# A change to a kernel

A Trainium2 kernel in Tile. Each change is traced through the code before it is run; then its result is given, and at the end why.

## The inputs

From the reference program:

~~~python
D_MODEL = 1024
BATCH = 1
SEQ = 1024
DEPTH = 1
D_FF = 2816
HEAD_DIM = 64
NSA_HEADS = 8
NSA_KV_GROUPS = 2
NSA_HPG = NSA_HEADS // NSA_KV_GROUPS
CMP_BLOCK = 32
CMP_STRIDE = 16
CMP_HIDDEN = 256
SEL_BLOCK = 64
SEL_TOP_N = 16
SEL_Q_BLOCK = 64
WINDOW = 512
WIN_Q_BLOCK = 128
FOX_HEADS = 8
FOX_Q_BLOCK = 128
MEM_LEN = 256
MEM_HEADS = 4
MEM_HEAD_DIM = D_MODEL // MEM_HEADS
NUM_BUCKETS = 32
MAX_DISTANCE = 128
RMS_EPS = 1e-6
NEG_INF = -1e30
FORCE_BONUS = 1e4
NSA_Q = NSA_HEADS * HEAD_DIM
NSA_KV = NSA_KV_GROUPS * HEAD_DIM
FOX_W = FOX_HEADS * HEAD_DIM
IN_SPLITS = (NSA_Q, NSA_KV, NSA_KV, NSA_KV, NSA_KV, NSA_KV, NSA_KV, 3 * NSA_HEADS,
             FOX_W, FOX_W, FOX_W, FOX_HEADS, D_MODEL, D_MODEL)
IN_WIDTH = NSA_Q + 6 * NSA_KV + 3 * NSA_HEADS + 3 * FOX_W + FOX_HEADS + 2 * D_MODEL
kernel_name = 'hybrid_nsa_fox_macaron'
~~~

The reference program's inputs, by name, type and shape:

~~~text
x: float32 [1, 1024, 1024]
mem: float32 [1, 256, 1024]
rel_bias_table: float32 [32, 8]
ffn1_norm: float32 [1, 1024]
ffn1_w_gate: float32 [1, 1024, 2816]
ffn1_w_up: float32 [1, 1024, 2816]
ffn1_w_down: float32 [1, 2816, 1024]
mix_norm: float32 [1, 1024]
mix_w_in: float32 [1, 1024, 4896]
mix_b_forget: float32 [1, 8]
cmp_pos_k: float32 [1, 32, 64]
cmp_pos_v: float32 [1, 32, 64]
cmp_k_w1: float32 [1, 2048, 256]
cmp_k_w2: float32 [1, 256, 64]
cmp_v_w1: float32 [1, 2048, 256]
cmp_v_w2: float32 [1, 256, 64]
w_up_nsa: float32 [1, 512, 1024]
w_up_fox: float32 [1, 512, 1024]
mix_w_out: float32 [1, 1024, 1024]
mem_q_norm: float32 [1, 1024]
mem_kv_norm: float32 [1, 1024]
mem_w_q: float32 [1, 1024, 1024]
mem_w_kv: float32 [1, 1024, 2048]
mem_w_o: float32 [1, 1024, 1024]
ffn2_norm: float32 [1, 1024]
ffn2_w_gate: float32 [1, 1024, 2816]
ffn2_w_up: float32 [1, 1024, 2816]
ffn2_w_down: float32 [1, 2816, 1024]
final_norm: float32 [1024]
~~~

## The kernel

This version passes the check below. Parts that the changes do not touch are left out, as marked.

~~~python
import math
from contextlib import ExitStack
import numpy as np
import concourse.bass as bass
import concourse.tile as tile
from concourse import mybir
from concourse.masks import make_identity
F32 = mybir.dt.float32
F32R = mybir.dt.float32r
BF16 = mybir.dt.bfloat16
AF = mybir.ActivationFunctionType
ALU = mybir.AluOpType
AX = mybir.AxisListType.X
PSUM = bass.MemoryType.PSUM
DRAM = bass.MemoryType.DRAM
P = 128
S = 1024
D = 1024
NT = S // P
KC = D // P
DFF = 2816
NFF = DFF // P
EPS = 1e-6
NEG = -1e30
_NORMS = ["ffn1_norm", "mix_norm", "mem_q_norm", "mem_kv_norm", "ffn2_norm", "final_norm"]
_OFF = dict(qn=0, kc=512, vc=640, ks=768, vs=896, kw=1024, vw=1152, g=1280, qf=1304, kf=1816,
            vf=2328, f=2840, ga=2848, gb=3872)
VW = 288
RVL = 384
def _pack(a):
    units, index = [], {}
    def add(key, u):
        u = u.reshape(P, -1)
        if u.shape[1] < 1024:
            u = np.concatenate([u, np.zeros((P, 1024 - u.shape[1]), np.float32)], 1)
        index[key] = len(units)
        units.append(u)
    def col(key, w, c0, n=P):
        add(key, w[:, c0:c0 + n].reshape(-1, P, n).transpose(1, 0, 2))
    def ffn(n):
        for c in range(NFF):
            col(("g" + n, c), a[f"ffn{n}_w_gate"][0], c * P)
            col(("u" + n, c), a[f"ffn{n}_w_up"][0], c * P)
            add(("d" + n, c), a[f"ffn{n}_w_down"][0][c * P:(c + 1) * P])
# ... lines 45 to 79 left out
def _bucket(n):
    nf = np.maximum(n, 1).astype(np.float32)
    large = 16 + (np.log(nf / np.float32(16)) / np.float32(math.log(8.0)) * np.float32(16)).astype(np.int32)
    return np.where(n < 16, n, np.minimum(large, 31))
def _constants():
    p, c = np.arange(P)[:, None], np.arange(P)[None, :]
    tri = np.where(c > p, -NEG, 0.0)
    win = np.where(c <= p, -NEG, 0.0)
    upper = np.where(p <= c, 1.0, 0.0)
    row = np.where(p >= 31, 1.0, 0.0)
    cst = np.concatenate([tri, win, upper, row], 1).astype(np.float32)
    dist = 255 - np.arange(RVL)
    hot = (np.arange(32)[:, None] == _bucket(dist)[None, :]) & (dist >= 0)[None, :]
    neg = np.broadcast_to(np.where(dist < 0, -NEG, 0.0), (8, RVL))
    return cst, hot.astype(np.float32), np.ascontiguousarray(neg, np.float32)
# ... lines 95 to 110 left out
class Filler:
    def __init__(self, blk, hT, mx, pp, gates):
        self.blk, self.hT, self.mx, self.pp = blk, hT, mx, pp
        self.gates, self.todo, self.cur = list(gates), [], None
        self.units = 0
        self.ready = {}
        self.stretch, self.extra = 1.1, 300.0
    def add(self, key, evac):
        self.todo.append((key, evac))
    def weight(self, key):
        if key not in self.ready:
            self.ready[key] = self.blk.weight(key)
        return self.ready[key]
    def upcoming(self):
        keys = [k for k, _ in self.todo] + self.gates
        return keys[0] if keys else None
    def chunk(self, key, evac):
        w = self.weight(key)
        del self.ready[key]
        for hf in range(2):
            ps = self.pp.tile([P, 512], F32, name="pj", tag="mm", bufs=1)
            for k in range(KC):
                if hf == 0 and k == 3 and self.upcoming():
                    self.weight(self.upcoming())
                for a, b in ((0, 0), (0, 1), (1, 0)):
                    self.blk.nc.tensor.matmul(ps, w[a][:, k * P:(k + 1) * P], self.hT[hf][b][:, k, :],
                                              start=k == 0 and a == b == 0, stop=k == KC - 1 and a == 1)
                    yield 216
            r = evac(hf, ps)
            yield None
            if r is not None:
                for _ in r:
                    yield None
    def gate_evac(self, key):
        name, c = key
        nc = self.blk.nc
        def evac(hf, ps):
            t = self.mx.tile([P, 512], F32, name="tg", tag="tg", bufs=1)
            nc.scalar.activation(t, ps, AF.Tanh, scale=0.5)
            nc.gpsimd.dma_start(self.blk.gd[name][c, :, hf * 512:hf * 512 + 512], t)
        return evac
    def begin(self, gates=True):
        if self.todo:
            key, evac = self.todo.pop(0)
        elif self.gates and gates:
            key = self.gates.pop(0)
            evac = self.gate_evac(key)
        else:
            return False
        self.cur = self.chunk(key, evac)
        return True
    def share(self, x, y, z):
        dve = act = pe = 0.0
        rows = lambda g: [n * P for n in g["nb"]]
        if x:
            for n in rows(x):
                dve += 1.04 * n + 70 + (200 if x["mask"] is not None else 0) + (135 if x["cmp"] else 0)
                pe += 2 * max(n, 256) / 2.4 + (110 if x["cmp"] else 0)
        if y:
            for n, on in zip(rows(y), y["on_act"]):
                act += 0.83 * n + 190 + (330 if y["cmp"] else 0)
                dve += 145 + (100 if y["cmp"] else 0)
                if on:
                    act += 0.83 * n + 150
                else:
                    dve += 0.52 * n + 65
        if z:
            for b0, n, k in z["banks"]:
                act += 0.83 * 256 * n + 55
                dve += 1.04 * 256 * n + 70
                pe += n * 428
            if z["last"]:
                dve += 400
                act += 264
        return max(0.0, max(dve, act) * self.stretch + self.extra - pe)
    def __call__(self, ns, gates=True):
        while ns > 0:
            if self.cur is None and not self.begin(gates):
                return
            try:
                v = next(self.cur)
            except StopIteration:
                self.cur = None
                continue
            if v is None:
                return
            ns -= v
    def finish(self, gates=False):
        while self.cur is not None or self.todo or (gates and self.gates):
            self(1e9, gates)
class Block:
    def __init__(self, ctx, tc, io, index, upto=99):
        self.ctx, self.tc, self.nc, self.io, self.index = ctx, tc, tc.nc, io, index
        self.upto = upto
        pool = lambda name, bufs, **k: ctx.enter_context(tc.tile_pool(name=name, bufs=bufs, **k))
        nc = self.nc
        self.const = pool("const", 1)
        self.ident = self.const.tile([P, P], F32, name="ident")
        make_identity(nc, self.ident)
        self.mhalf = self.const.tile([P, 1], F32, name="mhalf")
        nc.vector.memset(self.mhalf, -0.5)
        cst = self.const.tile([P, 3 * P + 1], F32, name="cst")
# ... lines 213 to 215 left out
        self.zeros = self.const.tile([P, P], F32, name="zeros")
        nc.vector.memset(self.zeros, 0.0)
        self.ones = self.const.tile([P, P], F32, name="ones")
        nc.vector.memset(self.ones, 1.0)
        self.wp = pool("wp", 3)
        self.hp = pool("hp", 2)
        self.dr = pool("dr", 1, space=DRAM)
    def weight(self, key, pool=None):
        nc = self.nc
        pool = pool or self.wp
        raw = self.wp.tile([P, 1024], F32, name="wraw", bufs=2)
        nc.sync.dma_start(raw, self.io["w"][self.index[key]])
        hi = pool.tile([P, 1024], F32R, name="whi")
        nc.scalar.copy(hi, raw)
        lo = pool.tile([P, 1024], F32R, name="wlo")
        nc.vector.tensor_sub(lo, raw, hi.bitcast(F32))
        return hi, lo
    def mm3(self, out, a, b, first, last):
        mm = self.nc.tensor.matmul
        mm(out, a[0], b[0], start=first, stop=False)
        mm(out, a[0], b[1], start=False, stop=False)
        mm(out, a[1], b[0], start=False, stop=last)
    def gain(self, name, pool):
        g = pool.tile([P, D], F32, name="gain", tag="gain", bufs=1)
        j = _NORMS.index(name)
        self.nc.gpsimd.dma_start(g, self.io["gains"][j:j + 1, :].to_broadcast([P, D]))
        return g
    def rms(self, x, g, out):
        nc = self.nc
        junk = self.sm.tile([P, D], BF16, name="junk", bufs=1)
        ss = self.sm.tile([P, 1], F32, name="ss")
        nc.scalar.activation(junk, x, AF.Square, scale=1.0 / math.sqrt(D), accum_out=ss)
        v = self.sm.tile([P, 1], F32, name="var")
        nc.gpsimd.tensor_scalar_add(v, ss, EPS)
        r = self.sm.tile([P, 1], F32, name="rstd")
        nc.gpsimd.tensor_tensor(r, v, self.mhalf, op=ALU.pow)
        nc.vector.scalar_tensor_tensor(out, x, r, g, op0=ALU.mult, op1=ALU.mult)
    def norm_T(self, x, g, hT, off, pp, tag):
        nc = self.nc
        xn = self.sm.tile([P, D], F32, name="xn", bufs=2)
        self.rms(x, g, xn)
        for j in range(KC // 4):
            ps = pp.tile([P, 4, P], F32, name="psT", tag=tag)
            for q in range(4):
                k = 4 * j + q
                self.tr(ps[:, q, :], xn[:, k * P:(k + 1) * P])
            hi = hT[0][:, 4 * j:4 * j + 4, off:off + P]
            nc.scalar.copy(hi, ps)
            nc.vector.tensor_sub(hT[1][:, 4 * j:4 * j + 4, off:off + P], ps, hi.bitcast(F32))
    def new_hT(self):
        return [[self.hp.tile([P, KC, 512], F32R, name=f"hT{s}") for s in ("hi", "lo")] for _ in range(2)]
    def tr(self, out, src):
        k = src.shape[0]
        self.nc.tensor.transpose(out, src, self.ident[0:k, 0:k])
    def proj_T(self, key, hT, pp, evac, tag="mm", bufs=None):
        w = self.weight(key)
        for hf in range(len(hT)):
            n = hT[hf][0].shape[2]
            ps = pp.tile([P, n], F32, name="pj", tag=tag, bufs=bufs)
            for k in range(KC):
                self.mm3(ps, [z[:, k * P:(k + 1) * P] for z in w], [z[:, k, :] for z in hT[hf]],
                         k == 0, k == KC - 1)
            evac(hf, ps)
    def split(self, src, hi, lo):
        self.nc.scalar.copy(hi, src)
        self.nc.vector.tensor_sub(lo, src, hi.bitcast(F32))
    def ffn(self, n, x, hT, done):
        nc, tc = self.nc, self.tc
        with tc.tile_pool(name="ffn" + n, bufs=3) as fp, \
                tc.tile_pool(name="ffnd" + n, bufs=2) as dp, \
                tc.tile_pool(name="ffnps" + n, bufs=4, space=PSUM) as pp:
            def up(c, ws, g, hf):
                pg = pp.tile([P, 512], F32, name="pg", tag="mm")
                pu = pp.tile([P, 512], F32, name="pu", tag="mm")
# ... lines 290 to 293 left out
                sil = fp.tile([P, 512], F32, name="sil")
                nc.scalar.activation(sil, pg, AF.Silu)
                gu = fp.tile([P, 512], F32, name="gu")
# ... lines 297 to 299 left out
            def down(t, gs, wd):
                for ch in range(2):
                    po = pp.tile([P, 512], F32, name="po", tag="acc")
                    for q in range(len(gs)):
                        self.mm3(po, [z[:, t * P:(t + 1) * P] for z in gs[q]],
                                 [z[:, ch * 512:ch * 512 + 512] for z in wd[q]],
                                 q == 0, q == len(gs) - 1)
                    xs = x[t][:, ch * 512:ch * 512 + 512]
                    nc.vector.scalar_tensor_tensor(xs, po, 0.5, xs, op0=ALU.mult, op1=ALU.add)
            for c0 in range(0, NFF, 2):
                group = (c0, c0 + 1)
                gs = [[fp.tile([P, S], F32R, name=f"g{s}", bufs=4) for s in ("hi", "lo")] for _ in group]
                if c0 + 2 < NFF:
# ... lines 313 to 317 left out
                    for t in range(NT):
                        down(t, gs, wd)
                else:
                    wd = None
                    for hf in range(2):
                        for c, g in zip(group, gs):
# ... lines 324 to 328 left out
    def memory_kv(self, load_x):
        nc, tc, io = self.nc, self.tc, self.io
        self.kd = self.dr.tile([8, P, 2, 256], F32, name="kd")
        self.vd = self.dr.tile([2, 2, P, 2, 512], F32, name="vd")
        with tc.tile_pool(name="mkv", bufs=2) as mp, tc.tile_pool(name="mkvps", bufs=4, space=PSUM) as pp:
            g = self.gain("mem_kv_norm", mp)
            mT = [mp.tile([P, KC, 256], F32R, name=f"mT{s}", bufs=1) for s in ("hi", "lo")]
            for t in range(2):
                m = mp.tile([P, D], F32, name="m")
                nc.sync.dma_start(m, io["mem"][t])
                self.norm_T(m, g, mT, t * P, pp, "T")
            for c in range(8):
                load_x(c)
                def evac(hf, ps):
                    kt = mp.tile([P, 2, 256], F32R, name="kt")
                    self.split(ps, kt[:, 0, :], kt[:, 1, :])
                    nc.gpsimd.dma_start(self.kd[c], kt.bitcast(F32))
                self.proj_T(("mk", c), [mT], pp, evac)
            for ch in range(2):
                pv = [pp.tile([P, 512], F32, name="pv", tag="mm") for _ in range(2)]
# ... lines 349 to 355 left out
                for t in range(2):
                    vt = mp.tile([P, 2, 512], F32R, name="vt")
                    self.split(pv[t], vt[:, 0, :], vt[:, 1, :])
                    nc.gpsimd.dma_start(self.vd[ch, t], vt.bitcast(F32))
    def compress(self, hT, mx):
        nc, tc, io = self.nc, self.tc, self.io
        kcc = [mx.tile([P, 64], F32, name=f"kcc_{g}") for g in range(2)]
        vcs = [mx.tile([64, P], F32R, name=f"vcs_{g}") for g in range(2)]
        with tc.tile_pool(name="cmp", bufs=1) as cp, tc.tile_pool(name="cmpps", bufs=1, space=PSUM) as pp:
            self.bias_rows(cp, pp)
            blocks = []
            for which in "kv":
                kc = cp.tile([P, 2, S], F32, name="kcraw", bufs=2)
                nc.vector.memset(kc[64:P, :, S - 1:S], 0.0)
                def evac(hf, ps):
                    for g in range(2):
                        src = ps[64 * g:64 * g + 64, :]
                        nc.scalar.copy(kc[0:64, g, hf * 512:hf * 512 + 512], src)
                        if hf == 0:
                            nc.scalar.copy(kc[64:P, g, 0:511], src[:, 1:512])
                        else:
                            nc.scalar.copy(kc[64:P, g, 511:1023], src)
                self.proj_T((which + "c", 0), hT, pp, evac, bufs=5)
                blocks.append(kc)
            for wi, which in enumerate("kv"):
                kc = blocks[wi]
                pos = cp.tile([P, 16], F32, name="pos", bufs=2)
                nc.gpsimd.dma_start(pos, io["pos"][wi])
                w2r = cp.tile([P, 2, 64], F32, name="w2r", bufs=2)
                nc.gpsimd.dma_start(w2r, io["w2"][wi])
                w2 = [cp.tile([P, 2, 64], F32R, name=f"w2{s}", bufs=2) for s in ("hi", "lo")]
                self.split(w2r, *w2)
                flat = cp.tile([P, 16, 2, 64], F32, name="flat")
# ... lines 389 to 395 left out
                fl = [cp.tile([P, 16, P], F32R, name=f"flat{s}") for s in ("hi", "lo")]
                self.split(flat.rearrange("p a g n -> p a (g n)"), *fl)
                ph = pp.tile([P, 256], F32, name="ph", tag="c", bufs=2)
# ... lines 399 to 404 left out
                v = cp.tile([P, 256], F32, name="gv")
                nc.scalar.copy(v, ph)
                u = cp.tile([P, 256], F32, name="gu")
# ... lines 408 to 412 left out
                pt = pp.tile([P, 2, P], F32, name="pt", tag="c", bufs=2)
                for q in range(2):
                    self.tr(pt[:, q, :], u[:, q * P:(q + 1) * P])
                ht = [cp.tile([P, 2, P], F32R, name=f"ht{s}") for s in ("hi", "lo")]
                nc.scalar.activation(ht[0], pt, AF.Copy, scale=0.5)
                nc.vector.scalar_tensor_tensor(ht[1], pt, 0.5, ht[0].bitcast(F32), op0=ALU.mult, op1=ALU.subtract)
                if which == "k":
                    po = pp.tile([64, P], F32, name="pk", tag="c", bufs=2)
# ... lines 421 to 426 left out
                else:
                    for g in range(2):
                        po = pp.tile([64, 64], F32, name="pvc", tag="c", bufs=2)
# ... lines 430 to 434 left out
        return kcc, vcs
    def gates(self, name, hT, tp, pp, chunks, tag="mm", bufs=None):
        nc = self.nc
        for c in chunks:
            def evac(hf, ps):
                t = tp.tile([P, 512], F32, name="tg", tag="tg", bufs=1)
                nc.scalar.activation(t, ps, AF.Tanh, scale=0.5)
                nc.gpsimd.dma_start(self.gd[name][c, :, hf * 512:hf * 512 + 512], t)
            self.proj_T((name, c), hT, pp, evac, tag, bufs)
    def bias_rows(self, mx, pp):
        nc, io = self.nc, self.io
        hot = mx.tile([32, RVL], F32, name="hot")
        nc.gpsimd.dma_start(hot, io["hot"])
        neg = mx.tile([8, RVL], F32, name="neg")
        nc.gpsimd.dma_start(neg, io["neg"])
        tb = mx.tile([32, 8], F32, name="tb")
        nc.gpsimd.dma_start(tb, io["tbl"])
        last = mx.tile([32, 8], F32, name="last")
        nc.gpsimd.dma_start(last, io["tbl"][31:32, :].to_broadcast([32, 8]))
        nc.vector.tensor_sub(tb, last, tb)
        ps = pp.tile([8, RVL], F32, name="pr", tag="c", bufs=2)
        nc.tensor.matmul(ps, tb, hot, start=True, stop=True)
        nc.vector.tensor_add(neg, ps, neg)
        row = self.dr.tile([1, 8 * RVL], F32, name="rvrow")
        nc.gpsimd.dma_start(row.rearrange("o (h u) -> (o h) u", u=RVL), neg)
        self.rv = self.dr.tile([P, 8 * RVL], F32, name="rv")
        nc.gpsimd.dma_start(self.rv, row.to_broadcast([P, 8 * RVL]))
    def bias_tile(self, c, mx):
        nc = self.nc
        bs = [mx.tile([P, S], F32, name="bias", tag="b", bufs=2) for _ in range(2)]
        e = mx.tile([P, 2, P], F32, name="be", bufs=1)
        nc.gpsimd.memset(e[:, :, 0:47], 0.0)
        nc.gpsimd.memset(e[:, :, 63:128], -NEG)
        for h, b in enumerate(bs):
            nc.gpsimd.memset(b[:, 0:768], 0.0)
            at = (2 * c + h) * RVL + 127
            src = self.rv[0:1, at:at + 1]
            nc.gpsimd.dma_start(b[:, 768:], bass.AP(tensor=src.tensor, offset=src.offset,
                                                    ap=[[8 * RVL - 1, P], [1, 256]]))
            nc.gpsimd.tensor_copy(e[:, h, 47:63], b[:, 783:1024:16])
        return bs, e
    def evac_q(self, Q, hi_at):
        nc = self.nc
        def evac(hf, ps):
            sl = slice(hf * 512, hf * 512 + 512)
            for e in range(2):
                h0 = hi_at[e]
                src, hi = ps[64 * e:64 * e + 64, :], Q[e][h0:h0 + 64, sl]
                nc.scalar.activation(hi, src, AF.Copy, scale=-0.125)
                nc.vector.scalar_tensor_tensor(Q[e][64 - h0:128 - h0, sl], src, -0.125, hi.bitcast(F32),
                                               op0=ALU.mult, op1=ALU.subtract)
        return evac
    def evac_k(self, K1, K2):
        nc = self.nc
        def evac(hf, ps):
            sl = slice(hf * 512, hf * 512 + 512)
            for e in range(2):
                src = ps[64 * e:64 * e + 64, :]
                nc.scalar.copy(K1[e][0:64, sl], src)
                nc.scalar.copy(K1[e][64:P, sl], src)
                nc.vector.tensor_sub(K2[64 * e:64 * e + 64, sl], src, K1[e][64 * e:64 * e + 64, sl].bitcast(F32))
        return evac
    def evac_v(self, V, mx, pp):
        nc = self.nc
        def evac(hf, ps):
            vt = mx.tile([P, 512], F32, name="vt", tag="tg", bufs=1)
            nc.scalar.copy(vt, ps)
            yield
            pt = pp.tile([P, 4, 2, 64], F32, name="pvt", tag="T", bufs=2)
            for q in range(4):
                self.tr(pt[:, q].rearrange("p h d -> p (h d)"), vt[:, q * P:(q + 1) * P])
            for e in range(2):
                v = V[e][:, 4 * hf:4 * hf + 4, :]
                self.split(pt[:, :, e, :], v[:, :, 0:64], v[:, :, 64:P])
        return evac
    def g_scores(self, g, e, ps_s):
        mm = self.nc.tensor.matmul
        i, r, k0, nb = g["i"][e], g["r"], g["k0"], g["nb"][e]
        ps = ps_s.tile([P, S], F32, name="s")
        if nb <= 4:
            off, pieces = 0, [(0, 0, max(2, nb))]
        else:
            a = min(4, nb - 2)
            off = (4 - a) * P
            pieces = [(off, 0, a), (512, a, nb - a)]
        Q = g["Q"][e]
        q = Q[:, i * P:(i + 1) * P]
        q1 = Q[r:r + 64, i * P:(i + 1) * P]
        for at, b, n in pieces:
            ks = slice((k0 + b) * P, (k0 + b + n) * P)
            out = ps[:, at:at + n * P]
            mm(out, q, g["K1"][:, ks], start=True, stop=False)
            mm(out, q1, g["K2"][r:r + 64, ks], start=False, stop=True)
        if g["cmp"]:
            mm(ps[:, 896:960], q.bitcast(F32), g["cmp"][0], start=True, stop=True)
        g["s"][e] = (ps, off)
    def ttr_min(self, out, a, b, acc):
        self.nc.vector.tensor_tensor_reduce(out=out, in0=a, in1=b, op0=ALU.add, op1=ALU.min,
                                            scale=1.0, scalar=3.0e38, accum_out=acc)
    def g_bias(self, g, e, mx):
        nc = self.nc
        ps, off = g["s"][e]
        n = g["nb"][e] * P
        s = ps[:, off:off + n]
        if g["mask"] is not None:
            at = n - P if g["kind"] == "fox" else 0
            nc.vector.tensor_add(s[:, at:at + P], s[:, at:at + P], g["mask"])
        m = mx.tile([P, 2], F32, name="m", bufs=8)
        p = mx.tile([P, S], F32, name="p", bufs=6)
        b = g["bias"][e]
        b = b[:, 0:n] if g["kind"] == "fox" else b[:, S - n:]
        self.ttr_min(p[:, 0:n], s, b, m[:, 1:2])
        if g["cmp"]:
            z = p[:, 896:960]
            w0 = 56 - 8 * g["i"][e]
            self.ttr_min(z, ps[:, 896:960], g["cmp"][1][:, e, w0:w0 + 64], m[:, 0:1])
            g["z"][e] = z
        g["s"][e] = None
        g["p"][e], g["m"][e] = p, m
    def g_exp(self, g, e, mx):
        nc = self.nc
        n = g["nb"][e] * P
        p, m = g["p"][e], g["m"][e]
        l = mx.tile([P, 2], F32, name="l", bufs=8)
        nc.scalar.activation(p[:, 0:n], p[:, 0:n], AF.Exp, bias=m[:, 1:2], scale=-1.0, accum_out=l[:, 1:2])
        if g["cmp"]:
            z = g["z"][e]
            nc.scalar.activation(z, z, AF.Exp, bias=m[:, 0:1], scale=-1.0, accum_out=l[:, 0:1])
        g["l"][e] = l
    def g_rcp(self, g, e, mx):
        nc = self.nc
        l = g["l"][e]
        lo = 0 if g["cmp"] else 1
        r = mx.tile([P, 2], F32, name="r", bufs=8)
        nc.vector.reciprocal(r[:, lo:], l[:, lo:])
        if g["gate"]:
            nc.vector.tensor_mul(r[:, lo:], r[:, lo:], g["gate"][e])
        g["rs"][e] = r
    def g_scale(self, g, e):
        nc = self.nc
        n = g["nb"][e] * P
        p, r = g["p"][e], g["rs"][e]
        if g["on_act"][e]:
            nc.scalar.activation(p[:, 0:n], p[:, 0:n], AF.Copy, scale=r[:, 1:2])
        else:
            nc.vector.tensor_scalar_mul(p[:, 0:n], p[:, 0:n], r[:, 1:2])
        if g["cmp"]:
            nc.vector.tensor_scalar_mul(g["z"][e], g["z"][e], r[:, 0:1])
    def g_banks(self, g):
        nb = max(g["nb"])
        banks = [(b, min(2, nb - b), P) for b in range(0, nb, 2)]
        return banks + ([(0, 1, 64)] if g["cmp"] else [])
    def g_T(self, g, j, pp):
        b0, n, k = g["banks"][j]
        pt = pp.tile([P, 2, 2, P], F32, name="pt", tag="T", bufs=2)
        for b in range(n):
            for e in range(2):
                if k == 64:
                    src = g["z"][e]
                elif b0 + b < g["nb"][e]:
                    src = g["p"][e][:, (b0 + b) * P:(b0 + b + 1) * P]
                else:
                    src = self.zeros
                self.tr(pt[0:k, b, e, :], src)
        g["pt"][j] = pt
    def g_hi(self, g, j, mx):
        b0, n, k = g["banks"][j]
        hi = mx.tile([P, 2, 2 * P], F32R, name="pthi", bufs=2)
        src = g["pt"][j][0:k, 0:n].rearrange("p b e q -> p b (e q)")
        self.nc.scalar.copy(hi[0:k, 0:n, :], src)
        g["hi"][j] = hi
    def g_lo(self, g, j, mx):
        b0, n, k = g["banks"][j]
        lo = mx.tile([P, 2, 2 * P], F32R, name="ptlo", bufs=2)
        src = g["pt"][j][0:k, 0:n].rearrange("p b e q -> p b (e q)")
        self.nc.vector.tensor_sub(lo[0:k, 0:n, :], src, g["hi"][j][0:k, 0:n, :].bitcast(F32))
        g["lo"][j] = lo
    def g_pv(self, g, j, pp):
        b0, n, k = g["banks"][j]
        u = g["unit"]
        if "pv" not in u:
            u["pv"] = pp.tile([P, 2 * P], F32, name="pv", bufs=1)
            u["fresh"] = True
        for b in range(n):
            v = g["cmp"][2] if k == 64 else g["V"][:, g["k0"] + b0 + b, :]
            last = g["last"] and j == len(g["banks"]) - 1 and b == n - 1
            for z in ("hi", "lo"):
                self.nc.tensor.matmul(u["pv"], v, g[z][j][0:k, b, :], start=u["fresh"], stop=last and z == "lo")
                u["fresh"] = False
    def g_out(self, g, mx):
        nc = self.nc
        pv = g["unit"]["pv"]
        t = mx.tile([64, 2 * P], F32, name="tmp", bufs=1)
        nc.scalar.copy(t, pv[64:P, :])
        if g["kind"] == "fox":
            h, m = g["at"]
            o = mx.tile([64, 2 * P], F32, name="o", tag="o", bufs=1)
            nc.vector.tensor_add(o, pv[0:64, :], t)
            nc.gpsimd.dma_start(self.od[4 + h // 2, 64 * (h % 2):64 * (h % 2) + 64, m * 256:m * 256 + 256], o)
        else:
            c, i = g["at"]
            o = mx.tile([P, P], F32, name="o", tag="o", bufs=1)
            for e in range(2):
                nc.vector.tensor_add(o[64 * e:64 * e + 64, :], pv[0:64, e * P:(e + 1) * P], t[:, e * P:(e + 1) * P])
            nc.gpsimd.dma_start(self.od[c, :, i * P:(i + 1) * P], o)
    def group(self, **k):
        g = dict(mask=None, cmp=None, gate=None, k0=0, last=True, unit={}, on_act=(True, True))
        g.update(k)
        for n in ("s", "p", "z", "m", "l", "rs"):
            g[n] = [None, None]
        g["banks"] = self.g_banks(g)
        for n in ("pt", "hi", "lo"):
            g[n] = [None] * len(g["banks"])
        return g
    def nsa_groups(self, c, i, Q, K, V, kcs, be):
        gr, nb, unit = c // 2, i + 1, {}
        kcc, vcs = kcs
        common = dict(i=(i, i), r=64 * gr, Q=Q, bias=be[0], unit=unit, at=(c, i), kind="nsa")
        h = 2 * c
        k0 = max(0, i - 4)
        return [
            self.group(K1=K[0][0][gr], K2=K[0][1], V=V[0][gr], nb=(nb, nb), last=False, on_act=(False, False),
                       gate=[self.gate[:, i, 8 + h + e:9 + h + e] for e in range(2)], **common),
            self.group(K1=K[1][0][gr], K2=K[1][1], V=V[1][gr], nb=(nb - k0, nb - k0), k0=k0,
                       mask=self.win if i >= 4 else None, cmp=(kcc[gr], be[1], vcs[gr]), on_act=(True, False),
                       gate=[self.gate[:, i, h + e:h + e + 17:16] for e in range(2)], **common),
        ]
    def steps(self, pipe, groups, mx, pp, ps_s, fill):
        for new in groups:
            x, y, z = new, pipe[0], pipe[1]
            nb = len(z["banks"]) if z else 0
            budget = fill.share(x, y, z)
            parts = 2 * max(nb, 2) + 1
            some = lambda: fill(budget / parts)
            def bank(j):
                self.g_T(z, j, pp)
                self.g_hi(z, j, mx)
                some()
                self.g_lo(z, j, mx)
            if x:
                self.g_scores(x, 0, ps_s)
            if y:
                self.g_exp(y, 0, mx)
            if z:
                bank(0)
            else:
                some()
            if x:
                self.g_bias(x, 0, mx)
            if y:
                self.g_exp(y, 1, mx)
                self.g_rcp(y, 0, mx)
            if x:
                self.g_scores(x, 1, ps_s)
            if nb > 1:
                bank(1)
            some()
            if y:
                self.g_scale(y, 0)
                self.g_rcp(y, 1, mx)
            if nb:
                self.g_pv(z, 0, pp)
            if x:
                self.g_bias(x, 1, mx)
            for j in range(2, nb):
                bank(j)
                self.g_pv(z, j - 1, pp)
                some()
            if y:
                self.g_scale(y, 1)
            some()
            if nb > 1:
                self.g_pv(z, nb - 1, pp)
            if z and z["last"]:
                self.g_out(z, mx)
            pipe[0], pipe[1] = x, y
    def small_columns(self, hT, V, mx, sp, pp):
        nc = self.nc
        gf = sp(32, NT)
        ws = [self.weight(("sv", j)) for j in range(3)]
        for t in range(NT):
            ps = pp.tile([P, VW], F32, name="psv", tag="mm")
            off = (t % 4) * P
            for k in range(KC):
                w = [z[:, (k % 3) * VW:(k % 3 + 1) * VW] for z in ws[k // 3]]
                self.mm3(ps, [z[:, k, off:off + P] for z in hT[t // 4]], w, k == 0, k == KC - 1)
            for kind in range(2):
                for g in range(2):
                    v = V[kind][g]
                    j = kind * P + g * 64
                    self.split(ps[:, j:j + 64], v[:, t, 0:64], v[:, t, 64:P])
            nc.scalar.copy(gf[:, t, :], ps[:, 2 * P:VW])
        nc.scalar.activation(self.gate, gf[:, :, 0:24], AF.Tanh, scale=0.5)
        nc.vector.tensor_scalar(self.gate, self.gate, 0.5, 0.5, op0=ALU.mult, op1=ALU.add)
        nc.vector.tensor_scalar_mul(self.gate[:, 0, 0:8], self.gate[:, 0, 0:8], self.rowmask)
        return gf
    def forget(self, gf, sp, pp):
        nc = self.nc
        bf = sp(8)
        nc.gpsimd.dma_start(bf, self.io["bf"].to_broadcast([P, 8]))
        z, e, u, w = (sp(8, NT) for _ in range(4))
        nc.vector.tensor_tensor(z, gf[:, :, 24:32], bf.unsqueeze(1).to_broadcast([P, NT, 8]), op=ALU.add)
        nc.vector.scalar_tensor_tensor(e, z, -1.0, z, op0=ALU.mult, op1=ALU.max)
        nc.scalar.activation(e, e, AF.Exp, scale=-1.0)
        nc.vector.tensor_scalar_add(u, e, 1.0)
        nc.vector.tensor_scalar_add(w, u, -1.0)
        nc.vector.tensor_sub(w, e, w)
        nc.scalar.activation(e, u, AF.Ln)
        nc.vector.reciprocal(u, u)
        nc.vector.tensor_mul(w, w, u)
        nc.vector.tensor_add(e, e, w)
        ls = sp(NT, 8)
        nc.vector.scalar_tensor_tensor(ls.rearrange("p h b -> p b h"), z, 0.0, e, op0=ALU.min, op1=ALU.subtract)
        lp = sp(NT, 8)
        nc.vector.memset(lp[:, :, 0:1], 0.0)
        for b in range(1, NT):
            nc.vector.tensor_add(lp[:, :, b:b + 1], lp[:, :, b - 1:b], ls[:, :, b - 1:b])
        ps = pp.tile([P, 64], F32, name="pcs", tag="mm")
        flat = lambda t: t.rearrange("p h b -> p (h b)")
        nc.tensor.matmul(ps, self.upper, flat(ls), start=True, stop=False)
        nc.tensor.matmul(ps, self.ones, flat(lp), start=False, stop=True)
        cs = sp(64)
        nc.vector.tensor_copy(cs, ps)
        pt = pp.tile([64, P], F32, name="pct", tag="mm")
        self.tr(pt, cs)
        ct = sp(P)[0:64, :]
        nc.vector.tensor_copy(ct, pt)
        self.cd = self.dr.tile([8, S], F32, name="cd")
        nc.gpsimd.dma_start(self.cd.rearrange("h (b p) -> (h b) p", p=P), ct)
    def attention(self, hT):
        nc, tc = self.nc, self.tc
        with tc.tile_pool(name="mixc", bufs=1) as mc:
            self.gate = mc.tile([P, NT, 24], F32, name="gate")
            kcs = self.compress(hT, mc)
            with tc.tile_pool(name="mix", bufs=1) as mx:
                big = lambda n, tag, bufs: mx.tile([P, S], F32R, name=n, tag=tag, bufs=bufs)
                K = []
                V = [[mx.tile([P, NT, P], F32R, name="v", tag="V", bufs=4) for _ in range(2)] for _ in range(2)]
                with tc.tile_pool(name="mixp", bufs=7, space=PSUM) as pp:
                    for n in ("ks", "kw"):
                        K1, K2 = [big("k1", "K1", 4) for _ in range(2)], big("k2", "K2", 3)
                        self.proj_T((n, 0), hT, pp, self.evac_k(K1, K2))
                        K.append((K1, K2))
                    area = mx.tile([P, S], F32, name="area", tag="b", bufs=2)
                    used = [0]
                    def sp(n, m=None):
                        k = n * (m or 1)
                        v = area[:, used[0]:used[0] + k]
                        used[0] += k
                        return v if m is None else v.rearrange("p (m n) -> p m n", n=n)
                    gf = self.small_columns(hT, V, mx, sp, pp)
                    self.forget(gf, sp, pp)
                    Q = [big("q", "Q", 4) for _ in range(2)]
                    self.proj_T(("qn", 0), hT, pp, self.evac_q(Q, (0, 0)))
                with tc.tile_pool(name="ats", bufs=2, space=PSUM) as ps_s, \
                        tc.tile_pool(name="atm", bufs=1, space=PSUM) as pp, tc.manual_schedule():
                    gates = [("ga", j) for j in range(3, 8)] + [("gb", j) for j in range(8)]
                    fill = Filler(self, hT, mx, pp, gates)
                    pipe = [None, None]
                    fox = lambda: ([big("q", "Q", 4) for _ in range(2)], [big("k1", "K1", 4) for _ in range(2)],
                                   big("k2", "K2", 3),
                                   [mx.tile([P, NT, P], F32R, name="v", tag="V", bufs=4) for _ in range(2)])
                    def request(t):
                        for n, ev in (("qf", self.evac_q(t[0], (0, 64))), ("kf", self.evac_k(t[1], t[2])),
                                      ("vf", self.evac_v(t[3], mx, pp))):
                            fill.add((n, fill.units), ev)
                        fill.units += 1
                    for c in range(4):
                        be = self.bias_tile(c, mx)
                        if c < 3:
                            Qn = [big("q", "Q", 4) for _ in range(2)]
                            fill.add(("qn", c + 1), self.evac_q(Qn, (64 * ((c + 1) // 2),) * 2))
                        else:
                            cur = fox()
                            request(cur)
                        groups = [g for i in range(NT) for g in self.nsa_groups(c, i, Q, K, V, kcs, be)]
                        self.steps(pipe, groups, mx, pp, ps_s, fill)
                        fill.finish()
                        if c < 3:
                            Q = Qn
                    for u in range(4):
                        groups = []
                        for e in range(2):
                            h = 2 * u + e
                            cb = mx.tile([P, S], F32, name="cb", tag="b", bufs=2)
                            nc.gpsimd.dma_start(cb, self.cd[h:h + 1, :].to_broadcast([P, S]))
                            groups += [self.group(kind="fox", at=(h, m), i=(2 * m, 2 * m + 1), nb=(2 * m + 1, 2 * m + 2),
                                                  r=64 * e, Q=[cur[0][e]] * 2, K1=cur[1][e], K2=cur[2], V=cur[3][e],
                                                  bias=[cb, cb], mask=self.tri) for m in range(4)]
                        self.steps(pipe, groups[:2], mx, pp, ps_s, fill)
                        if u < 3:
                            nxt = fox()
                            request(nxt)
                        self.steps(pipe, groups[2:], mx, pp, ps_s, fill)
                        if u < 3:
                            fill.finish()
                            cur = nxt
                    self.steps(pipe, [None, None], mx, pp, ps_s, fill)
                    fill.finish(True)
    def combine(self):
        nc, tc = self.nc, self.tc
        y = self.new_hT()
        with tc.tile_pool(name="comb", bufs=2) as cp, tc.tile_pool(name="combp", bufs=4, space=PSUM) as pp:
            o = []
            for c in range(8):
                raw = cp.tile([P, S], F32, name="oraw")
                nc.sync.dma_start(raw, self.od[c])
                o.append([cp.tile([P, S], F32R, name=f"o{s}", bufs=8) for s in ("hi", "lo")])
                self.split(raw, *o[c])
            for j in range(4):
                wa, wb = self.weight(("ua", j)), self.weight(("ub", j))
                for q in range(2):
                    c = 2 * j + q
                    tg = []
                    for n in ("ga", "gb"):
                        t = cp.tile([P, S], F32, name="t" + n)
                        nc.sync.dma_start(t, self.gd[n][c])
                        tg.append(t)
                    for hf in range(2):
                        sl = slice(hf * 512, hf * 512 + 512)
                        v = []
                        for w, oc, t in ((wa, o[:4], tg[0]), (wb, o[4:], tg[1])):
                            ps = pp.tile([P, 512], F32, name="pu", tag="mm")
                            for k in range(4):
                                at = (q * 4 + k) * P
                                self.mm3(ps, [z[:, at:at + P] for z in w], [z[:, sl] for z in oc[k]], k == 0, k == 3)
                            r = cp.tile([P, 512], F32, name="yv", bufs=4)
# ... lines 862 to 869 left out
    def out_proj(self, name, y, x, wp, pp, done):
        nc = self.nc
        for ch in range(2):
            ws = [self.weight((name, ch, j), wp) for j in range(4)]
            for t in range(NT):
                po = pp.tile([P, 512], F32, name="po", tag="acc")
# ... lines 876 to 883 left out
    def cross(self, hT):
        nc, tc = self.nc, self.tc
        with tc.tile_pool(name="mem", bufs=2) as mp, tc.tile_pool(name="memp", bufs=2, space=PSUM) as pp:
            qs = []
            for c in range(8):
                q = [mp.tile([P, S], F32R, name=f"q{s}", bufs=8) for s in ("hi", "lo")]
                def evac(hf, ps):
                    sl = slice(hf * 512, hf * 512 + 512)
                    self.split(ps, q[0][:, sl], q[1][:, sl])
# ... lines 893 to 895 left out
            for h in range(4):
                kt = mp.tile([P, 2, 2, 256], F32R, name="kt")
                for j in range(2):
                    nc.sync.dma_start(kt[:, j].bitcast(F32), self.kd[2 * h + j])
                vt = mp.tile([P, 2, 2, 256], F32R, name="vt")
# ... lines 901 to 903 left out
                for hf in range(2):
                    pts = [pp.tile([P, 4, P], F32, name="pT", tag="T", bufs=4) for _ in range(2)]
                    for q in range(4):
                        t = 4 * hf + q
                        ps = pp.tile([P, 256], F32, name="sc", tag="sc")
# ... lines 909 to 911 left out
                        mn = mp.tile([P, 1], F32, name="mn", bufs=4)
                        nc.vector.tensor_reduce(mn, ps, axis=AX, op=ALU.max)
                        nc.vector.tensor_scalar_mul(mn, mn, -0.0625)
                        p = mp.tile([P, 256], F32, name="p", bufs=4)
                        l = mp.tile([P, 1], F32, name="l", bufs=4)
                        nc.scalar.activation(p, ps, AF.Exp, bias=mn, scale=0.0625, accum_out=l)
                        r = mp.tile([P, 1], F32, name="r", bufs=4)
                        nc.vector.reciprocal(r, l)
                        nc.vector.tensor_scalar_mul(p, p, r)
                        for b in range(2):
                            self.tr(pts[b][:, q, :], p[:, b * P:(b + 1) * P])
                    pt = []
                    for b in range(2):
                        z = [mp.tile([P, 512], F32R, name=f"pt{s}", bufs=4) for s in ("hi", "lo")]
                        src = pts[b].rearrange("p q n -> p (q n)")
                        self.split(src, *z)
                        pt.append(z)
                    for j in range(2):
                        po = pp.tile([P, 512], F32, name="po", tag="mm")
                        for b in range(2):
                            self.mm3(po, [vt[:, b, s, j * P:(j + 1) * P] for s in range(2)], pt[b], b == 0, b == 1)
                        self.split(po, o[hf][0][:, 2 * h + j, :], o[hf][1][:, 2 * h + j, :])
        return o
    def run(self):
        nc, tc, io = self.nc, self.tc, self.io
        dr = self.dr
        xd = dr.tile([NT, P, D], F32, name="xd")
        self.gd = {n: dr.tile([8, P, S], F32, name=n) for n in ("ga", "gb")}
        self.od = dr.tile([8, P, S], F32, name="od")
        scratch = lambda: tc.tile_pool(name="sm", bufs=4)
        hT = None
        with tc.tile_pool(name="x1", bufs=1) as xp, scratch() as self.sm:
            x = [xp.tile([P, D], F32, name=f"x{t}") for t in range(NT)]
            self.memory_kv(lambda t: nc.sync.dma_start(x[t], io["x"][t]))
            g = self.gain("ffn1_norm", self.sm)
            hT = self.new_hT()
            with tc.tile_pool(name="ps0", bufs=4, space=PSUM) as pp:
# ... lines 949 to 952 left out
            def done(t, pp, tag):
                nc.gpsimd.dma_start(xd[t], x[t])
                if not hT2:
                    hT2.extend(self.new_hT())
                self.norm_T(x[t], g2, hT2[t // 4], (t % 4) * P, pp, tag)
# ... lines 958 to 961 left out
        with tc.tile_pool(name="x2", bufs=1) as xp, scratch() as self.sm, \
                tc.tile_pool(name="wow", bufs=5) as wp, tc.tile_pool(name="wops", bufs=4, space=PSUM) as pp:
            g = self.gain("mem_q_norm", self.sm)
            x = [xp.tile([P, D], F32, name=f"x{t}") for t in range(NT)]
            for t in range(NT):
                nc.scalar.dma_start(x[t], xd[t])
            def done(t, pp, tag):
                nc.gpsimd.dma_start(xd[t], x[t])
                if t % 4 == 0:
                    hT3.append([self.hp.tile([P, KC, 512], F32R, name=f"hT{s}") for s in ("hi", "lo")])
                self.norm_T(x[t], g, hT3[t // 4], (t % 4) * P, pp, tag)
# ... lines 973 to 975 left out
        with tc.tile_pool(name="x3", bufs=1) as xp, scratch() as self.sm:
            g = self.gain("ffn2_norm", self.sm)
            x = [xp.tile([P, D], F32, name=f"x{t}") for t in range(NT)]
            for t in range(NT):
                nc.scalar.dma_start(x[t], xd[t])
            def done(t, pp, tag):
                if t % 4 == 0:
                    hT4.append([self.hp.tile([P, KC, 512], F32R, name=f"hT{s}") for s in ("hi", "lo")])
                self.norm_T(x[t], g, hT4[t // 4], (t % 4) * P, pp, tag)
            with tc.tile_pool(name="mow", bufs=5) as wp, tc.tile_pool(name="mops", bufs=4, space=PSUM) as pp:
                self.out_proj("mo", o, x, wp, pp, done)
            gf = self.gain("final_norm", self.sm)
            def final(t, pp, tag):
                out = self.sm.tile([P, D], F32, name="xn", bufs=2)
                self.rms(x[t], gf, out)
                nc.sync.dma_start(io["out"][t], out)
            self.ffn("2", x, hT4, final)
def build(nc, arrays, index, upto=99):
    import concourse.tile as _tile
    io = {}
    for name, a in arrays.items():
        io[name] = nc.dram_tensor(f"in_{name}_dram", a.shape, mybir.dt.from_np(a.dtype), kind="ExternalInput").ap()
    io["out"] = nc.dram_tensor("out_0_dram", (NT, P, D), F32, kind="ExternalOutput").ap()
    with _tile.TileContext(nc) as tc, ExitStack() as ctx:
        Block(ctx, tc, io, index, upto).run()
    return {f"in_{n}_dram": a for n, a in arrays.items()}
def kernel(**inputs):
    import concourse.bacc as _bacc
    from concourse.bass_utils import run_bass_kernel_spmd as _run
    arrays, index = _arrays(inputs)
    nc = _bacc.Bacc("TRN2", target_bir_lowering=False, num_devices=1)
    feeds = build(nc, arrays, index)
    r = _run(nc, [feeds], core_ids=[0])
    return r.results[0]["out_0_dram"].reshape(1, S, D)
~~~

## The check

Each version is built for the chip and then run in the instruction-level simulator with its race detector on. The run must end, and the outputs must be finite and agree with the reference within bounds. A version can fail by a data race, a semaphore race, a deadlock, NaN or inf, wrong values, a read of memory that it has not written, or a refusal by the build. The simulator fills memory that was never written with NaN and refuses most reads of bytes that still belong to an earlier tile. Tile gives a tile its slot at its first write; tiles of one tag take their slots in the order in which the code first writes them, while other ready work may be reordered; a deadlock over slots is found when the kernel is built.

## Change 1, to the kernel above

~~~diff
--- before.py
+++ after.py
@@ -500,7 +500,7 @@
             vt = mx.tile([P, 512], F32, name="vt", tag="tg", bufs=1)
             nc.scalar.copy(vt, ps)
             yield
-            pt = pp.tile([P, 4, 2, 64], F32, name="pvt", tag="T", bufs=2)
+            pt = pp.tile([P, 4, 2, 64], F32, name="pvt", tag="mm", bufs=1)
             for q in range(4):
                 self.tr(pt[:, q].rearrange("p h d -> p (h d)"), vt[:, q * P:(q + 1) * P])
             for e in range(2):
@@ -662,52 +662,65 @@
     def steps(self, pipe, groups, mx, pp, ps_s, fill):
         for new in groups:
             x, y, z = new, pipe[0], pipe[1]
+            late = pipe[2]
             nb = len(z["banks"]) if z else 0
             budget = fill.share(x, y, z)
-            parts = 2 * max(nb, 2) + 1
-            some = lambda: fill(budget / parts)
-            def bank(j):
-                self.g_T(z, j, pp)
-                self.g_hi(z, j, mx)
-                some()
-                self.g_lo(z, j, mx)
             if x:
                 self.g_scores(x, 0, ps_s)
-            if y:
-                self.g_exp(y, 0, mx)
             if z:
-                bank(0)
-            else:
-                some()
+                self.g_T(z, 0, pp)
+                self.g_hi(z, 0, mx)
             if x:
                 self.g_bias(x, 0, mx)
             if y:
+                self.g_exp(y, 0, mx)
+            if late:
+                late()
+            if nb > 1:
+                self.g_T(z, 1, pp)
+            fill(0.4 * budget)
+            if z:
+                self.g_lo(z, 0, mx)
+            if nb > 1:
+                self.g_hi(z, 1, mx)
+            if y:
                 self.g_exp(y, 1, mx)
                 self.g_rcp(y, 0, mx)
+            if nb > 1:
+                self.g_lo(z, 1, mx)
             if x:
                 self.g_scores(x, 1, ps_s)
             if nb > 1:
-                bank(1)
-            some()
+                self.g_pv(z, 0, pp)
+            if y:
+                self.g_rcp(y, 1, mx)
+            if x:
+                self.g_bias(x, 1, mx)
             if y:
                 self.g_scale(y, 0)
-                self.g_rcp(y, 1, mx)
-            if nb:
-                self.g_pv(z, 0, pp)
-            if x:
-                self.g_bias(x, 1, mx)
+            rest = 0.6 * budget / max(1, nb - 1)
+            if nb <= 2:
+                fill(rest)
             for j in range(2, nb):
-                bank(j)
+                self.g_T(z, j, pp)
+                self.g_hi(z, j, mx)
+                fill(rest)
+                self.g_lo(z, j, mx)
                 self.g_pv(z, j - 1, pp)
-                some()
-            if y:
+                if j == 2 and y:
+                    self.g_scale(y, 1)
+            if nb <= 2 and y:
                 self.g_scale(y, 1)
-            some()
-            if nb > 1:
+            if nb > 2:
+                fill(rest)
+            def late(z=z, nb=nb):
                 self.g_pv(z, nb - 1, pp)
-            if z and z["last"]:
-                self.g_out(z, mx)
-            pipe[0], pipe[1] = x, y
+                if z["last"]:
+                    self.g_out(z, mx)
+            pipe[:] = [x, y, late if z else None]
+        if groups and groups[-1] is None and pipe[2]:
+            pipe[2]()
+            pipe[2] = None
     def small_columns(self, hT, V, mx, sp, pp):
         nc = self.nc
         gf = sp(32, NT)
@@ -790,7 +803,7 @@
                         tc.tile_pool(name="atm", bufs=1, space=PSUM) as pp, tc.manual_schedule():
                     gates = [("ga", j) for j in range(3, 8)] + [("gb", j) for j in range(8)]
                     fill = Filler(self, hT, mx, pp, gates)
-                    pipe = [None, None]
+                    pipe = [None, None, None]
                     fox = lambda: ([big("q", "Q", 4) for _ in range(2)], [big("k1", "K1", 4) for _ in range(2)],
                                    big("k2", "K2", 3),
                                    [mx.tile([P, NT, P], F32R, name="v", tag="V", bufs=4) for _ in range(2)])
~~~

### Trace

1. The diff, hunk by hunk.
 - `evac_v`: the `pvt` tile moves from tag "T" (bufs=2) to tag "mm" (bufs=1) of pool `atm`. Its shape stays [P,4,2,64] F32 = 2048 B, one bank.
 - `steps`: reordered. `bank`, `some` and `parts` go. `late = pipe[2]` carries the last `g_pv` and `g_out` of a group into the next step. Tags touched: "s", "T", `pthi`, `ptlo`, `pv`, `p`, `m`, `l`, `r`, `tmp`, `o`. A flush follows the loop.
 - `attention`: `pipe` gets a third entry.

2. PSUM space. `ats` holds 2 tiles of 4096 B, so 4 banks. `atm` holds "mm" 1, "T" 2, `pv` 1 (1024 B padded to a bank). The sum is 8 of 8. The move creates no tag and no larger tile.

3. Can `pvt` and `pj` block each other in the one "mm" slot? In `chunk`, 24 matmuls of a half write `ps`. The evac generator's first trip emits `nc.scalar.copy(vt, ps)` and yields, and that is the last reader of `ps`. The second trip emits four `self.tr` into `pt`, then the two `self.split`. Only afterwards does `hf` = 1 write its `pj`. Only one `self.cur` exists, so no other "mm" tile is first written in between. `vt` (tag "tg", bufs=1) is read by those transposes before any later "tg" tile. Each slot request looks back to readers already emitted. No cycle here.

4. Closure semantics. `late` is read from `pipe[2]` at the top of the trip and rebound by `def late(z=z, nb=nb)`. Defaults freeze z and nb. `pipe[:] = [x, y, late if z else None]` stores it in the caller's list. With z None, nothing is stored, so `z["last"]` is never read on None.

5. Coverage of `g_pv`, by number of banks.
 - nb=1 (selection groups i=0 and i=1, fox m=0): no call in the step; late does bank 0.
 - nb=2: `g_pv(z, 0)` in the step, late does 1.
 - nb=4: 0 in the step, then the loop gives 1 and 2 at j=2,3; late does 3.
 Each bank is multiplied once, in the old order. The `last` flag in `g_pv` tests j == len-1, which late meets. Sums are unchanged.

6. Are `g["hi"]` and `g["lo"]` set before each `g_pv`? Banks 0 and 1 get hi and lo before `g_pv(z, 0)`. Bank j gets them before `g_pv(z, j - 1)`. When nb=1, `g_lo(z, 0)` is under `if z`. All are written within z's own step, and late runs one step later.

7. Slots of `pthi` and `ptlo`, two each. At the top of a step the previous z's last hi is still live for late; its bank before that was consumed by a `g_pv` emitted in that step. So `g_hi(z, 0)` takes the other slot. Then late() reads the old one, and `g_hi(z, 1)` comes after it. Next, `g_hi(z, 2)` needs bank 0's slot, and `g_pv(z, 0)` is already emitted; `g_hi(z, 3)` follows `g_pv(z, 1)`. `g_lo(z, 0)` is after late. Peak is two live for each tag, and each first write follows the release in code order. Had `g_hi(z, 1)` stood above late, it would have had to wait for late's `g_pv`; it does not stand there.

8. Tag "T", two slots. `g_T(z, 0)` and `g_T(z, 1)` are both live before `g_lo(z, 0)`. The previous step's tiles had their last reader, `g_lo`, emitted in that step. The fill between them holds no "T" tile any more. `g_T(z, 2)` needs tile 0, whose hi and lo are emitted. Could filler transposes still use "T"? Only `evac_v` did, and it is on "mm" now. Closed.

9. `pv`, bufs=1. A new unit's first `g_pv` comes either later in a step whose top half ran the previous unit's late with `g_out`, or in the following late. For NSA, the selection group has last=False: its late runs before the window group's `g_pv(z, 0)`, with the same `unit` and `fresh` already False. `start=True` clears the bits of a whole bank on the quadrants written, as the Trainium skill's PSUM page says; `pv` has its bank alone, so T and mm writes between do not disturb the open group.

10. Softmax order for y. `g_exp(y,0)`, `g_exp(y,1)`, `g_rcp(y,0)`, `g_rcp(y,1)`, `g_scale(y,0)`: each follows its producer. `g_scale(y,1)` comes at j == 2 when nb > 2, or under `nb <= 2 and y`, including nb=0 in the opening steps. Exactly once on every path, before the next step transposes p.

11. `p`, bufs=6. Two tiles each of x, y, z are live. When `g_bias(x, 0)` writes, the group before z has had all its `g_T` emitted; late reads hi/lo only, not p. `m`, `l`, `r` with 8 each hold fewer than 8. The "s" tiles: `g_scores(x,1)` has a second slot, and both `g_bias` calls are emitted before the next step's scores.

12. Does late hold V tiles too long for the filler? Tag "V" has 4 slots. At c=3 the first fox pair takes the gr=0 slots, whose last `g_pv` is emitted early in c=2. At u=0, `groups[:2]` are steps 0 and 1, and the last NSA group is z in step 1, so its late (reading `vcs[1]`; V[1][1] was last read by `g_pv(z, 2)` in step 1) runs in step 2, after `request(nxt)`. Would a fill write the new V before it? In step 2, no fill precedes `late()`; moreover vf follows the qf and kf chunks. For u=1 and 2 the same count holds, and there late does read the old V. K1, K2 and Q have their last readers in `g_scores`, unmoved in step. Closed by `late()` standing above `fill(0.4 * budget)`.

13. Bias tiles, tag "b": the readers `g_bias` all occur in x's step, so `bias_tile` and `cb` see finished emission as before.

14. Drain. With `[None, None]`: the first trip has y = G, z = G-1 and runs late(G-2). The second has z = G and runs late(G-1). Then `groups[-1] is None and pipe[2]` runs late(G). For ordinary lists `groups[-1]` is a dict, so no early flush. All `od` writes happen inside the pools.

15. Cross-engine waits. The section is under `tc.manual_schedule()`. Every dependence and slot release found above points to an earlier instruction, so in-order engines cannot form a cycle. Semaphores are generated; no operand, shape or engine changed. New bank overlaps between engines remain dependences through tile accesses. Fill sizes stay finite: `max(1, nb-1)` guards nb = 0 and 1, and `finish` completes leftovers.

16. Weighing. No fault was found. The riskiest new access is the delayed `g_pv(z, nb - 1)` of hi/lo and V against two-slot and four-slot tags; it is closed by `late()` coming before `g_hi(z, 1)`, `g_lo(z, 0)` and the step's first fill. The omitted parts do not touch the reordered section. The forecast is a pass.

Verdict before the run: it passes the check (chance of passing: 90 in 100).

### Result

The version passed the check.

## Why change 1 passed

A near version deadlocked:

~~~text
DeadlockException: Deadlock detected!
Tile wraw_12016 (needed by I-12017, InstDMACopy from kernel.py::227) is waiting for a slot of tag 'wraw' (without tag= or offset=, a tile's tag is its name) of pool 'wp' (bufs=2); all of that tag's slots are held by wraw_11587, wraw_11921.
Tile pvt_11307 (needed by I-11308, InstMatmult from kernel.py::269) is waiting for a slot of tag 'T' of pool 'atm' (bufs=2); all of that tag's slots are held by pt_11281, pt_11302.
Tile cb_11486 (needed by I-11487, InstDMACopy from kernel.py::833) is waiting for a slot of tag 'b' of pool 'mix' (bufs=2); all of that tag's slots are held by bias_10188, bias_10189.
[cut]
~~~

From that version to this one:

~~~diff
--- before.py
+++ after.py
@@ -501,5 +501,5 @@
             nc.scalar.copy(vt, ps)
             yield
-            pt = pp.tile([P, 4, 2, 64], F32, name="pvt", tag="T", bufs=2)
+            pt = pp.tile([P, 4, 2, 64], F32, name="pvt", tag="mm", bufs=1)
             for q in range(4):
                 self.tr(pt[:, q].rearrange("p h d -> p (h d)"), vt[:, q * P:(q + 1) * P])
~~~

The most fragile place is `fill(0.4 * budget)`. It now runs after `self.g_T(z, 0, pp)` and, when nb > 1, `self.g_T(z, 1, pp)`. Both "T" slots are then occupied, and both `g_lo` calls come later. The old `bank(j)` ran its filler with one `pt` open, leaving the second slot free for `pvt`.

In the near version `evac_v` still took `pvt` from "T". The message shows this: `pvt_11307`, needed by `I-11308`, waits while `pt_11281` and `pt_11302` hold both slots. Likely the cycle closes on VectorE. The filler's `self.split` of `pvt` is written before the `g_lo` subtractions that would free a `pt`, and that split needs the blocked transposes. The `wraw_12016` and `cb_11486` waits are likely downstream.

With `tag="mm", bufs=1`, `pvt` needs the slot of `pj`. The last reader of `pj`, `nc.scalar.copy(vt, ps)`, is written before the `yield`. The next `pj` comes only after the splits of `pvt`. The bank count stays at 4 + 1 + 2 + 1 = 8.

The deciding rule is the one that "The check" states for Tile, and the message fits it: a tile takes its slot at its first write, and tiles of one tag do so in code order. A release written behind its own waiter on an in-order engine cannot arrive.

On a chip. No chip run of this version is shown, and a pass in the simulator leaves that open.

The trace in hindsight. Step 8 decided it: it saw both `pt` tiles live across the fill and that only `evac_v` had used "T" there. Step 3 closed the new home of `pvt` on "mm". Neither spelled out the cycle that the old tag would make; the near run shows the wait of `pvt` on "T", not the whole cycle. Recounts agree: 24 matmuls per half, 8 banks, at most two live `pthi` and two live `ptlo`, and three `late` calls over the drain. The pass settles the slot questions of steps 7, 8, 9 and 12 for the build, and in the simulator the order of the delayed `g_pv` and `g_out`. The order spoken of in step 7, with `g_hi(z, 1)` above `late()`, is not run. No step rested on left-out lines.

To carry over. When a reordering keeps more tiles of one tag open across a call that emits filler work, list every tag the filler can first write there. Check that each such slot's last reader is already written before that call.
